# A change to a kernel

A Trainium2 kernel in raw Bass. Each change is traced through the code before it is run; then its result is given, and at the end why.

## The inputs

From the reference program:

~~~python
D_MODEL = 1024
BATCH = 1
SEQ = 256
DEPTH = 1
DEC_BATCH = 8
DEC_SEQ = 4
PAST_LEN = 2048
PAGE_SIZE = 128
D_MIX = D_MODEL
D_ATTN = D_MIX // 2
D_SSM = D_MIX - D_ATTN
HEAD_DIM = 64
N_HEADS = D_ATTN // HEAD_DIM
N_KV_HEADS = 2
GQA_GROUP = N_HEADS // N_KV_HEADS
WINDOW = 128
SSM_GROUP = 16
N_SSM_GROUPS = D_SSM // SSM_GROUP
SSM_STATE = 64
N_EXPERTS = 32
TOP_K = 4
D_FF = D_MODEL
SWIGLU_LIMIT = 7.0
SWIGLU_ALPHA = 1.702
MOE_BLOCK = 128
RMS_EPS = 1e-6
NEG_INF = -1e30
D_KV = N_KV_HEADS * HEAD_DIM
D_IN_PROJ = D_ATTN + 2 * D_KV + D_SSM
kernel_name = 'hymba_swa_sink_s5_moe_step'
~~~

The reference program's inputs, by name, type and shape:

~~~text
x_prompt: float32 [1, 256, 1024]
x_sample: float32 [8, 4, 1024]
cache_k: float32 [1, 8, 128, 2, 64]
cache_v: float32 [1, 8, 128, 2, 64]
state_ssm_re: float32 [1, 8, 32, 64]
state_ssm_im: float32 [1, 8, 32, 64]
norm_mix_g: float32 [1, 1024]
w_in: float32 [1, 1024, 1280]
q_norm_g: float32 [1, 64]
k_norm_g: float32 [1, 64]
attn_sinks: float32 [1, 8]
ssm_lambda_re: float32 [1, 32, 64]
ssm_lambda_im: float32 [1, 32, 64]
ssm_b_re: float32 [1, 32, 64, 16]
ssm_b_im: float32 [1, 32, 64, 16]
ssm_c_re: float32 [1, 32, 16, 64]
ssm_c_im: float32 [1, 32, 16, 64]
ssm_d: float32 [1, 32, 16]
ssm_log_dt: float32 [1, 32]
w_glu: float32 [1, 512, 1024]
b_glu: float32 [1, 1024]
attn_out_norm_g: float32 [1, 512]
ssm_out_norm_g: float32 [1, 512]
w_out: float32 [1, 1024, 1024]
norm_ffn_g: float32 [1, 1024]
w_router: float32 [1, 1024, 32]
b_router: float32 [1, 32]
w_gate_up: float32 [1, 32, 1024, 2048]
b_gate_up: float32 [1, 32, 2048]
w_down: float32 [1, 32, 1024, 1024]
b_down: float32 [1, 32, 1024]
~~~

## The kernel

This version passes the check below. Parts that the changes do not touch are left out, as marked.

~~~python
import numpy as np
import concourse.bass as bass
from concourse import mybir
F32 = mybir.dt.float32
I32 = mybir.dt.int32
U32 = mybir.dt.uint32
ALU = mybir.AluOpType
ACT = mybir.ActivationFunctionType
AX = mybir.AxisListType
P = 128
D = 1024
KT = D // P
NP, NB, NS = 256, 8, 4
NSAMP = NB * NS
# ... lines 15 to 18 left out
HD = 64
NG, SG, SS = 32, 16, 64
ST = NG * SS // P
NE, TOPK = 32, 4
SLOTS = 64
HALF = D // 2
MT = 96
# ... lines 26 to 31 left out
FEW = 32
# ... lines 33 to 44 left out
TT = ((0, P), (P, P), (2 * P, T - 2 * P))
# ... lines 46 to 59 left out
def build(nc, a):
# ... lines 61 to 68 left out
    GU, DN = 0, 65536
# ... lines 70 to 83 left out
    v_tok = sb("v_tok", [3, P], GU + 60672)
# ... lines 85 to 111 left out
    taps = sb("taps", [CT, P], o)
# ... lines 113 to 222 left out
    banks = nc.alloc_psum_tensor("banks", [P, 8 * 512], F32)
    pb = [banks[:, 512 * k:512 * k + 512] for k in range(8)]
# ... lines 225 to 227 left out
    def S(name):
        if name not in sems:
            sems[name] = nc.alloc_semaphore(name)
        return sems[name]
    x_in = [S(f"x_in{h}") for h in range(2)]
    for n in ("par_in cols_in b_in ones_in const_in c_in mask_in cache_in wglu_in wout_in "
              "w1_in late_in out_done "
              "xsq_ready xg_ready sum_ready ms_ready r_mix_ready u_proj un_ready u_ready proj_done proj_free "
              "sq_ready qk_sum vs_ready rq_ready qk_ready v_ready v_turned v_tok_ready "
              "par_dve par_act w1c_ready v_zero_ready v_power bt_turned bt_ready k_ready kd_ready tz_ready "
              "mag4_ready r_scan_ready x_ready x_free hin_ready hlast_ready "
              "y_done y_ready ysq_ready y_poly tanh_ready gelu_ready "
              "score_ready score_used neg_ready exp_done sum_inv p_ready pt_turned pt_ready pv_ready a_part_ready "
              "asq_ready asum_ready qs_ready av_ready ar_ready cleared outA_done xmid_ready "
# ... lines 242 to 289 left out
    def first_gu(sp, x, rows):
        for r in rows:
# ... lines 292 to 322 left out
            x = [expert_at(k, i * 2 + (k + 2)) for k in range(2)]
            dn(x[0], i * 2, 0)
            gu(x[0], i * 2 + 1)
            dn(x[1], i * 2 + 1, 1)
            gu(x[1], i * 2 + 2)
        x = [expert_at(k, NE - 2 + k) for k in range(2)]
        dn(x[0], NE - 4, 0)
        gu(x[0], NE - 3)
        gu(x[1], NE - 2)
        for h in range(2):
            sp.wait_ge(S("dn_used"), (NE - 3) * 4 + 2 * (h + 1))
            if h == 0:
                load_dn(sp, x[1], 0, 1)
        src = a["w_dn"][bass.ds(x[1], 1), 2:4].rearrange("o c p k f -> (o c p k) f").rearrange("(p i) f -> p i f", i=4)
        sp.dma_start(dn_ring[3][:, 0:2], src[:, 0:2]).then_inc(dn_in[3], 16)
        sp.dma_start(dn_ring[3][:, 2:4], src[:, 2:4]).then_inc(S("dn_last"), 16)
    LAST_PARTS = ((0, 3, False), (2, 1, True), (1, 2, True), (3, 0, True))
    def last_pair(c, banks_at):
        return xT[:, c::4], pair[banks_at].rearrange("p (h f) -> p h f", h=2)[:, :, 0:T]
    def vsq(c):
        return (p1, p2)[c // 2][:, c % 2]
    def v_glu(x, c):
        return g_rot[c % 2][:, x]
    def toeplitz_block(sp, j, tau):
        n = P - 32 * tau
        sp.dma_start(Tz[32 * tau:32 * tau + 32].rearrange("p (q j) c -> p q j c", j=4)[:, :, j, 32 * tau:],
                     taps[32 * j:32 * j + 32, :, 0:n]).then_inc(S("tz_ready"), 16)
    def y_piece(copy, j, t, *how):
        rows = slice(32 * t, 32 * t + 32)
        copy(yT[32 * j:32 * j + 32, :, t:T:L], pb[j][rows, 0:CT * NC].rearrange("p (q c) -> p q c", q=CT), *how).then_inc(
            S("y_ready"), 1)
    def gelu_tmp(c):
        return qT[:, c]
    def gelu_square(act, c):
        if c == 0:
            act.wait_ge(S("y_ready"), 16)
        nc.scalar.activation(gelu_tmp(c), yT[:, c], ACT.Square).then_inc(S("ysq_ready"), 1)
    def gelu_tanh(act, c):
        act.wait_ge(S("y_poly"), c + 1)
# ... lines 362 to 367 stand in the diff
            sp.dma_start(xT[:, 4 * h:4 * h + 4, :], a["xT"][:, 4 * h:4 * h + 4, :]).then_inc(x_in[h], 16)
        for c in range(CT):
            sp.dma_start(w_in[:, c], a["w_in"][:, c]).then_inc(wu_in[c], 16)
        for c in range(3):
            sp.dma_start(w_in[:, 4 + 2 * c:6 + 2 * c], a["w_in"][:, 4 + 2 * c:6 + 2 * c]).then_inc(wq_in[c], 16)
        sp.dma_start(cacheK[:], a["cacheK"]).then_inc(S("cache_in"), 16)
        sp.dma_start(cacheV[:], a["cacheV"]).then_inc(S("cache_in"), 16)
        sp.dma_start(w_r[:], a["w_r"]).then_inc(S("late_in"), 16)
        sp.dma_start(b_gu[:], a["b_gu"]).then_inc(S("late_in"), 16)
        sp.dma_start(b_dn[:], a["b_dn"]).then_inc(S("late_in"), 16)
        for d in range(L):
            tau = L - 1 - d
            sp.wait_ge(S("w1c_ready"), d + 1)
            if d == 0:
                sp.wait_ge(S("cleared"), 2)
            for j in range(4):
                for h in range(2):
                    sp.dma_start(W1[32 * tau + SG * h:32 * tau + SG * h + SG, j, :, :, SS * h:SS * h + SS],
                                 W1c[32 * j + SG * h:32 * j + SG * h + SG, d]).then_inc(S("w1_in"), 16)
        sp.wait_ge(S("v_zero_ready"), 6)
        sp.dma_start(mask_p[:], a["mask_p"]).then_inc(S("mask_in"), 16)
        sp.dma_start(mask_s[:], a["mask_s"]).then_inc(S("mask_in"), 16)
        sp.dma_start(w_out[:], a["w_out"][:, 0:CT]).then_inc(S("wout_in"), 16)
        sp.wait_ge(S("qk_ready"), 2)
        sp.wait_ge(S("v_tok_ready"), 3)
        sp.wait_ge(S("v_ready"), 1)
        sp.dma_start(a["new_k"][:], kT[:, P:T]).then_inc(S("out_done"), 16)
        sp.dma_start(a["new_v"][:], vT[:, P:T]).then_inc(S("out_done"), 16)
        sp.wait_ge(S("cache_in"), 32)
        sp.dma_start(a["roll_k"][:], cacheK[:, :, NS:WIN]).then_inc(S("out_done"), 16)
        sp.dma_start(a["roll_v"][:], cacheV[NS:WIN]).then_inc(S("out_done"), 16)
        sp.wait_ge(S("kd_ready"), 2)
        sp.wait_ge(S("cleared"), 4)
        for j in range(4):
            for tau in range(4):
                toeplitz_block(sp, j, tau)
        sp.wait_ge(S("x_ready"), 2)
        sp.dma_start(w_glu[:], a["w_glu"]).then_inc(S("wglu_in"), 16)
        sp.wait_ge(S("asum_ready"), 1)
        first_gu(sp, 0, range(0, 5))
        sp.wait_ge(S("y_done"), 4)
        sp.wait_ge(S("hlast_ready"), 2)
# ... lines 410 to 435 left out
        for k, c in enumerate((0, 2, 1, 3)):
# ... lines 437 to 442 left out
    def _(pe):
# ... lines 444 to 483 left out
        def inputs(half):
            if half == 0:
# ... lines 486 to 490 left out
            for n in range(8):
                t = 8 * half + n
# ... lines 493 to 497 left out
        def kernels():
            pe.wait_ge(S("v_tok_ready"), 3)
# ... lines 500 to 507 left out
            last.then_inc(S("k_ready"), 1)
# ... lines 509 to 516 left out
        def busy(bank, src, n):
            for _ in range(n):
                mm(pb[bank][:, 0:src.shape[1]], ident[:], src, True, True)
        def score(n):
            kind, kv, part = SCORES[n]
            bank = pb[5 + n % 2]
            if n >= 2:
                pe.wait_ge(S("score_used"), n - 1)
            elif n == 0:
                pe.wait_ge(S("proj_free"), 5)
                pe.wait_ge(S("qk_ready"), 2)
            else:
                pe.wait_ge(S("v_ready"), 1)
            rows = slice(HD * kv, HD * kv + HD)
            if kind == "p0":
                for i in range(4):
                    last = mm(bank[:, i * P:(i + 1) * P], qT[rows, i, 0:P], kT[rows, 0:P], True, True)
            elif kind == "p1":
                for i in range(2):
                    last = mm(bank[:, i * 2 * P:(i + 1) * 2 * P], qT[rows, 2 * part + i, P:2 * P], kT[rows, 0:2 * P],
                              True, True)
            elif kind == "s":
                pe.wait_ge(S("qs_ready"), 1)
                pe.wait_ge(S("cache_in"), 32)
                last = mm(bank[:], q_s[rows], cacheK[rows, 4 * part:4 * part + 4, :], True, True)
            else:
                last = mm(bank[:, 0:NSAMP], q_s[rows], kT[rows, NP:T], True, True)
            last.then_inc(S("score_ready"), 1)
        def turn(n):
            kind, kv, part = TURNS[n]
            bank = pb[5 + n % 2]
            if n < 2:
                pe.wait_ge(S("score_used"), 12)
            else:
                pe.wait_ge(S("pt_ready"), n - 1)
            pe.wait_ge(S("p_ready"), {"p0": 1, "p1": 2, "s": 3 + kv, "n": 3 + kv}[kind])
            for i in range(1 if kind == "n" else 4):
                if kind == "p0":
                    src = s_p0[:, 4 * kv + i]
                elif kind == "p1":
                    src = s_p1[:, 4 * kv + i, part * P:(part + 1) * P]
                elif kind == "s":
                    src = s_s[:, kv, (4 * part + i) * WIN:(4 * part + i + 1) * WIN]
                else:
                    src = s_s[:, kv, NB * WIN:]
                m = src.shape[1]
# ... lines 563 to 572 stand in the diff
                at = [PT_AT[k] * P for k, u in enumerate(TURNS) if u[1] == kv]
                if n == 0:
                    last = mm(out, v_tok[:, 0, d], pT[:, at[0]:at[0] + 512], True, True, tile_position=(0, HD * kv))
                elif n == 1:
                    for b in range(2):
                        last = mm(out, v_tok[:, b, d], pT[:, at[1 + b]:at[1 + b] + 512], b == 0, b == 1,
                                  tile_position=(0, HD * kv))
                else:
                    pe.wait_ge(S("cache_in"), 32)
                    for b in range(NB):
                        f = at[3 + b // 4] + (b % 4) * P
                        mm(out[:, 0:P], cacheV[:, b, d], pT[:, f:f + P], b == 0, False, tile_position=(0, HD * kv))
                    last = mm(out[:, 0:P], v_tok[0:NSAMP, 2, d], pT[0:NSAMP, at[5]:at[5] + P], False, True,
                              tile_position=(0, HD * kv))
            last.then_inc(S("pv_ready"), 1)
        def turn_gate_bias():
            pe.wait_ge(S("late_in"), 48)
            pe.wait_ge(S("un_ready"), CT)
            src = b_gu[:].rearrange("p (g b k) -> p b g k", b=2, k=2)
            dst = pb[0].rearrange("p (g i k) -> p i g k", i=2, k=2)
            for i in range(2):
                for b in range(2):
                    last = mm(dst[HD * b:HD * b + HD, i], ident[:, i:P:2], src[:, b], True, True,
                              tile_position=(0, HD * b))
            last.then_inc(S("bias_turned"), 1)
        turn_b(0)
        turn_gate_bias()
        for n in range(6):
            score(n)
        pe.wait_ge(S("vs_ready"), 5)
        for t, (f, n) in enumerate(TT):
            pe.transpose(pb[7][0:n, t * P:(t + 1) * P], vT[:, f:f + n], ident[:]).then_inc(S("v_turned"), 1)
        turn_b(1)
        for n in range(6, 12):
            score(n)
        inputs(0)
        kernels()
# ... lines 610 to 619 stand in the diff
            for k in range(CT):
                last = mm(pb[4 + m % 4][:, 0:T], w_out[:, k, m * P:(m + 1) * P], aT[:, k], k == 0, k == CT - 1)
            last.then_inc(S("outA_done"), 1)
        pe.wait_ge(S("wout_in"), 16)
# ... lines 624 to 629 stand in the diff
        outputs(0)
        pe.wait_ge(S("asq_ready"), 4)
        mm(pb[3][:, 0:T], ones[:], sq_a[:, 0], True, True).then_inc(S("asum_ready"), 1)
        outputs(1)
# ... lines 634 to 640 stand in the diff
            m = n // 2 + CT * (n % 2)
            if n >= 4:
                pe.wait_ge(S("ga_ready" if n % 2 == 0 else "th_glu"), n // 2 - 1)
            for k in range(CT):
                if n == 0:
                    pe.wait_ge(S("gelu_ready"), k + 1)
                last = mm(pb[n % 4][:, 0:T], w_glu[:, k, m * P:(m + 1) * P], yT[:, k], k == 0, k == CT - 1)
            last.then_inc(S("glu_done"), 1)
        pe.wait_ge(S("xmid_ready"), KT)
        for c in range(CT - 1):
            pe.wait_ge(S("ssq_ready"), c + 1)
            mm(pb[4][:, 0:T], ones[:], vsq(c), c == 0, False)
        pe.wait_ge(S("late_in"), 48)
        pe.wait_ge(S("xmid_ready"), KT)
        for i in range(2):
            for q in range(4):
                last = mm(pb[6][NE * q:NE * q + NE, i * P:(i + 1) * P],
                          b_dn[:].rearrange("p (e k) -> p k e", k=KT)[:, 2 * q + i], ident[:], True, True,
                          tile_position=(0, NE * q))
        last.then_inc(S("bias_turned"), 1)
        def router_part(h):
            def square(q):
                pe.wait_ge(S("x2sq_ready"), 4 * h + q + 1)
                return mm(pb[4][NE * q:NE * q + NE, 0:T], ones[:, 0:NE], x2sq[:, q], h == 0, h == 1,
                          tile_position=(0, NE * q))
            def logit(q):
                k, g = 4 * h + q, (q + 1) % 4
                pe.wait_ge(S("xn_ready"), k + 1)
                return mm(pb[7][NE * g:NE * g + NE, 0:T], w_r[:, k], xg[:, k], h == 0, h == 1, tile_position=(0, NE * g))
            if h == 0:
                pe.wait_ge(S("sv_ready"), 1)
            for q in range(3):
                square(q)
            for q in range(3):
                logit(q)
            square(3).then_inc(S("x2sum_ready"), 1)
            last = logit(3)
            if h == 1:
                last.then_inc(S("logits_ready"), 1)
# ... lines 680 to 694 left out
        def fold_rows(bank, src, n):
            for t, (f, w) in enumerate(MTS):
                last = mm(pb[bank][0:w, t * n:(t + 1) * n], src[:, f:f + w], fold[:, 0:n], True, True)
            last.then_inc(S("logits_ready"), 1)
        for u in range(6):
            t, half = u // 2, u % 2
# ... lines 701 to 705 left out
            for k in range(4):
                last = pe.transpose(pb[XB[u]][0:n, k * P:(k + 1) * P], xg[:, 4 * half + k, f:f + n], ident[:])
# ... lines 708 to 774 left out
        def turn_hidden(w):
            for part, copied in enumerate(("g_copied", "l_copied")):
# ... lines 777 to 789 left out
        def combine_last():
# ... lines 791 to 793 left out
            for c, banks_at, added in LAST_PARTS:
                for h in range(2):
                    q = 2 * h + c // 2
                    rows = slice(FEW * q, FEW * q + FEW)
                    last = mm(pair[banks_at][:, 512 * h:512 * h + T], ye_s[rows, (c % 2) * P:(c % 2 + 1) * P], gT_s[rows],
# ... lines 799 to 850 left out
        def combine(p, w, s, kind, halves=(0, 1)):
# ... lines 852 to 857 left out
            for half in halves:
                if half and kind != "mid":
                    pe.wait_ge(S("acc_done"), p * 4 + 2)
                if kind != "few":
                    for n in range(2):
                        c = 2 * n + half
                        if half and kind == "mid":
                            pe.wait_ge(S("acc_done"), p * 4 + (n + 1))
                        for h in range(2):
                            rows = slice(SLOTS * h, SLOTS * h + SLOTS)
                            last = mm(pb[(2, 6)[n] + h][:, 0:T], ye[rows, c * P:(c + 1) * P], gT[rows], True, kind == "mid")
                        if kind == "mid":
                            last.then_inc(S("comb_done"), 1)
                if kind != "mid":
                    for n in range(2):
                        for q in (n, n + 2):
                            rows = slice(FEW * q, FEW * q + FEW)
                            last = mm(pb[(2, 6)[n] + q // 2][:, 0:T], ye_s[rows, half * P:(half + 1) * P], gT_s[rows],
                                      kind == "few", True, tile_position=(FEW * q, 0))
                        last.then_inc(S("comb_done"), 1)
        def gate_bias(halves):
            pe.wait_ge(S("gT_ready"), 1)
            pe.wait_ge(S("bias_ready"), 2)
            for i in halves:
                for n in range(2):
                    if i:
                        pe.wait_ge(S("acc_done"), n + 1)
                    for h in range(2):
                        q = 2 * h + n
                        rows = slice(NE * q, NE * q + NE)
                        last = mm(pb[(2, 6)[n] + h][:, 0:T], bdnT[rows, i * P:(i + 1) * P], gT[rows], True, True,
                                  tile_position=(NE * q, 0))
                    last.then_inc(S("comb_done"), 1)
        def expert(p, w, s, kind, before, after, j, fill):
# ... lines 892 to 905 left out
            for half, rows in enumerate((range(4, second), range(second, 8))):
                if before == "bias":
                    gate_bias((half,))
                else:
                    combine(p, w_before, s_before, before, (half,))
                gate_up(p, w, s, kind, rows)
# ... lines 912 to 967 left out
    def _(act):
        A = nc.scalar.activation
# ... lines 970 to 973 left out
        for x, src in enumerate(("c_re", "c_im")):
# ... lines 975 to 1002 left out
        HALVES = [(slice(HD * h, HD * h + HD), slice(SG * h, SG * h + SG)) for h in range(2)]
        act.wait_ge(S("cleared"), 1)
        A(V[:, :, 0, 0], cT[:, 0], ACT.Copy).then_inc(S("v_zero_ready"), 1)
        A(V[:, :, 1, 0], cT[:, 1], ACT.Copy, scale=-1.0).then_inc(S("v_zero_ready"), 1)
        for x, sign in ((0, 1.0), (1, -1.0)):
            for rows, c in HALVES:
                A(v16[0][rows, :, x], cT[rows, x, :, c], ACT.Copy, scale=sign).then_inc(S("v_zero_ready"), 1)
        def place_power(d):
            act.wait_ge(S("v_power"), d + 1)
            for rows, c in HALVES:
                A(V[rows, :, :, d + 1, c], v16[(d + 1) % 2][rows], ACT.Copy).then_inc(S("v_zero_ready"), 1)
        def scan_factors():
            act.wait_ge(S("b_in"), 17)
            act.wait_ge(S("const_in"), 96)
            act.wait_ge(S("mag4_ready"), 1)
            for t in range(ST):
                last = A(r_scan[:, t], wide(scan_pat[:, 0:T:L], 1, 2), ACT.Copy, scale=mag4[:, t:t + 1])
            last.then_inc(S("r_scan_ready"), 1)
        scan_factors()
        def place_inputs(j):
            act.wait_ge(S("un_ready"), CT)
            rows = slice(32 * j, 32 * j + 32)
            for tau in range(L):
                A(U4[32 * tau:32 * tau + 32, j], uN[rows, :, tau], ACT.Copy).then_inc(S("u_ready"), 1)
        for i in range(5):
            act.wait_ge(S("proj_done"), i + 1)
            bank = pb[5 + i % 2][:, 0:T]
            if i:
                act.wait_ge(S("qk_sum"), i)
            A(qsq[:], bank, ACT.Square).then_inc(S("sq_ready"), 1)
            A(qT[:, i] if i < 4 else kT[:], bank, ACT.Copy, scale=col(C_GQ if i < 4 else C_GK)).then_inc(
                S("proj_free"), 1)
            if i < 4:
                place_inputs(i)
                if i:
                    place_power(i - 1)
        for heads in (slice(0, CT), slice(CT, CT + 1)):
            rsqrt(vv[:, heads], vv[:, heads], vv[:, heads], [("vs_ready", heads.stop)], "rq_ready")
        place_power(3)
        def place_b(x):
            act.wait_ge(S("bt_turned"), x + 1)
            if x == 0:
                act.wait_ge(S("cleared"), 3)
            for h in range(2):
                A(bT[SS * h:SS * h + SS, x].rearrange("p q (j h c) -> p h (q j) c", h=2, c=SG)[:, h],
                  pb[4][0:SS].rearrange("p (j h c) -> p h j c", h=2, c=SG)[:, h], ACT.Copy).then_inc(S("bt_ready"), 1)
        place_b(0)
        act.wait_ge(S("bias_turned"), 1)
# ... lines 1051 to 1056 stand in the diff
                pieces = [(s_p0[:, i], i) for i in range(8)]
            elif n == 1:
                pieces = [(s_p1[:, i], 8 + i) for i in range(8)]
            else:
                pieces = [(s_s[:, n - 2], 14 + n)]
            act.wait_ge(S("neg_ready"), 1 if n < 2 else 2)
            for k, (ap, i) in enumerate(pieces):
                last = A(ap, ap, ACT.Exp, bias=st_neg[:, i:i + 1], accum_out=st_sum[:, i:i + 1])
            last.then_inc(S("exp_done"), 1)
        def weights(n):
            if n == 0:
                pieces = [(s_p0[:, i], i) for i in range(8)]
            elif n == 1:
                pieces = [(s_p1[:, i], 8 + i) for i in range(8)]
            else:
                pieces = [(s_s[:, n - 2], 14 + n)]
            act.wait_ge(S("sum_inv"), min(n, 2) + 1)
            for ap, i in pieces:
                last = A(ap, ap, ACT.Copy, scale=st_sum[:, i:i + 1])
            last.then_inc(S("p_ready"), 1)
        def sink_part(cols_of):
            A(st_snk[:, cols_of], st_snk[:, cols_of], ACT.Exp).then_inc(S("exp_done"), 1)
        def place_weights(n):
            act.wait_ge(S("pt_turned"), n + 1)
            kind = TURNS[n][0]
            rows, width = (NSAMP, P) if kind == "n" else (P, 512)
            A(pT[0:rows, PT_AT[n] * P:PT_AT[n] * P + width], pb[5 + n % 2][0:rows, 0:width], ACT.Copy).then_inc(
                S("pt_ready"), 1)
        softmax_part(0)
        sink_part(slice(0, 8))
        softmax_part(1)
# ... lines 1088 to 1098 stand in the diff
        weights(3)
        for n in range(6, 12):
            place_weights(n)
        act.wait_ge(S("tz_ready"), 16 * 16)
# ... lines 1103 to 1109 stand in the diff
                last = A(aT[:, i, n * P:n * P + w], rows[:, i], ACT.Copy, scale=col(C_GATT + i))
            last.then_inc(S("a_part_ready"), 1)
            if n == 2:
                A(sq_a[:, :, n * P:n * P + w], rows, ACT.Square).then_inc(S("asq_ready"), 1)
        for j in range(4):
            act.wait_ge(S("y_done"), j + 1)
            for t in range(2):
                y_piece(A, j, t, ACT.Copy)
            if j == 0:
                rsqrt(v_rot[:, 0], v_rot[:, 0], v_rot[:, 0], [("av_ready", 1)], "ar_ready")
        for c in range(CT):
            gelu_square(act, c)
        for c in range(CT):
            gelu_tanh(act, c)
        for c in range(CT):
            act.wait_ge(S("glu_done"), 2 * c + 1)
            if c >= 2:
                act.wait_ge(S("s_ready"), c - 1)
            A(v_glu(0, c), pb[(2 * c) % 4][:, 0:T], ACT.Identity, scale=0.5, bias=col(C_BA + c)).then_inc(S("ga_ready"), 1)
            act.wait_ge(S("glu_done"), 2 * c + 2)
            A(v_glu(1, c), pb[(2 * c + 1) % 4][:, 0:T], ACT.Tanh, scale=0.25, bias=col(C_BG + c)).then_inc(S("th_glu"), 1)
            if c:
                act.wait_ge(S("s_ready"), c)
                A(vsq(c - 1), uT[:, c - 1], ACT.Square).then_inc(S("ssq_ready"), 1)
        load_log_exp()
        act.wait_ge(S("s_ready"), CT)
        A(vsq(CT - 1), uT[:, CT - 1], ACT.Square).then_inc(S("ssq_ready"), 1)
        rsqrt(v_rot[:, 0], v_rot[:, 0], v_rot[:, 0], [("sv_ready", 1)], "sr_ready")
        for k in range(KT):
            act.wait_ge(S("x2_ready"), k + 1)
            if k == 4:
                act.wait_ge(S("x2sum_ready"), 1)
            if k == 0:
                act.wait_ge(S("sn_ready"), CT)
            A(x2sq[:, k % 4], xT[:, k], ACT.Square).then_inc(S("x2sq_ready"), 1)
        act.wait_ge(S("x2sum_ready"), 2)
        A(sumT[:], pb[4][:, 0:T], ACT.Copy).then_inc(S("r2sum_ready"), 1)
        rsqrt(rt[0:MT], rt[0:MT], rt[0:MT], [("x2v_ready", 2)], "rt_ready")
        act.wait_ge(S("bias_turned"), 2)
        A(bdnT[:], pb[6][:, 0:2 * P], ACT.Copy).then_inc(S("bias_ready"), 1)
        XB = (0, 1, 2, 3, 6, 7)
        act.wait_ge(S("outB_done"), KT)
        for u in range(6):
# ... lines 1153 to 1155 left out
            half = x_tok[u // 2][0:MT, (u % 2) * HALF:(u % 2 + 1) * HALF]
            A(half.rearrange("p (s i f) -> p s f i", i=GU_ROWS, f=P),
              pb[XB[u]][0:MT, :].rearrange("p (s f i) -> p s f i", i=GU_ROWS, f=P), ACT.Copy,
# ... lines 1159 to 1162 left out
        def act_gathered(g):
            act.wait_ge(S("gathered"), g + 1)
            A(gath[:], pb[5][:], ACT.Copy).then_inc(S("gath_ready"), 1)
        def act_turned(g):
            act.wait_ge(S("xe_turned"), g + 1)
            A(xe[:].rearrange("p c h s -> p (c h s)"), pb[6][:], ACT.Copy).then_inc(S("xe_ready"), 1)
        def act_gates(b):
            act.wait_ge(S("g_turned"), b + 1)
            A(gT[:], pb[7][:, 0:T], ACT.Copy).then_inc(S("gT_ready"), 1)
        def act_gate(e):
            act.wait_ge(S("g_acc"), e + 1)
            A(blocks_out(raw[:, 0]), blocks_in(pb[0]), ACT.Copy).then_inc(S("g_copied"), 1)
# ... lines 1175 to 1177 left out
        def act_result(p):
            act.wait_ge(S("dn_used"), p * 4 + 4)
            A(ye[:], pb[4][:], ACT.Copy, scale=0.5).then_inc(S("ye_ready"), 1)
        def act_gathered_s(g):
            act.wait_ge(S("gather_s"), g * 2 + 1)
            A(gath_s[:], pb[7][:, 0:2 * P], ACT.Copy).then_inc(S("copied_s"), 1)
        def act_turned_s(g):
            act.wait_ge(S("gather_s"), g * 2 + 2)
            A(xe_s[:].rearrange("p c q s -> p (c q s)"), pb[7][:, 2 * P:4 * P], ACT.Copy).then_inc(S("copied_s"), 1)
        def act_gates_s(s):
            act.wait_ge(S("g_turned_s"), s + 1)
            A(gT_s[:], pb[6][:, 0:T], ACT.Copy).then_inc(S("gT_s_ready"), 1)
        def act_raw_s(p):
            act.wait_ge(S("gu_used"), p * 8 + 8)
            A(blocks_out(raw_s[:]), blocks_in(pb[5]), ACT.Copy).then_inc(S("raw_s_ready"), 1)
# ... lines 1193 to 1195 left out
        def act_result_s(p):
            act.wait_ge(S("dn_used"), p * 4 + 4)
            A(ye_s[:], pb[7][:, 0:2 * P], ACT.Copy, scale=0.5).then_inc(S("ye_s_ready"), 1)
# ... lines 1199 to 1246 left out
        for n in (1, 3):
            act.wait_ge(S("comb_done"), 4 * NE + (n + 1))
            two, summed = last_pair(*LAST_PARTS[n][:2])
            A(two, summed, ACT.Copy).then_inc(S("tail_done"), 1)
# ... lines 1251 to 1264 left out
    def _(dve):
        X = nc.vector
# ... lines 1267 to 1282 left out
        link(X.scalar_tensor_tensor(out=ta, in0=tb, scalar=-TWO_PI_HI, in1=ta, op0=ALU.mult, op1=ALU.add))
        link(X.scalar_tensor_tensor(out=ta, in0=tb, scalar=-TWO_PI_LO, in1=ta, op0=ALU.mult, op1=ALU.add))
# ... lines 1285 to 1297 left out
        X.scalar_tensor_tensor(out=ta, in0=are, scalar=-1.0, in1=l_re, op0=ALU.add, op1=ALU.mult)
        X.scalar_tensor_tensor(out=ang, in0=are, scalar=-1.0, in1=l_im, op0=ALU.add, op1=ALU.mult)
# ... lines 1300 to 1336 left out
                dve.wait_ge(S("v_zero_ready"), 6 + 2 * (d - 1))
            n = 2 * ST * SG
            o1, o2 = [c[:].rearrange("p t x c -> p (t x c)")[:, 0:n].rearrange("p (t x c) -> p t x c", t=ST, x=2)
                      for c in (c1, c2)]
            src, dst = v16[d % 2][:], v16[(d + 1) % 2][:]
            X.tensor_tensor(o1, src, wide(wide(a_st[:, 0], 2, 2), 3, SG), ALU.mult)
            link(X.tensor_tensor(o2, src, wide(wide(a_st[:, 1], 2, 2), 3, SG), ALU.mult))
            X.tensor_tensor(dst[:, :, 0], o1[:, :, 0], o2[:, :, 1], ALU.add)
            X.tensor_tensor(dst[:, :, 1], o1[:, :, 1], o2[:, :, 0], ALU.subtract).then_inc(S("v_power"), 1)
        def powers(tab, first, m, n):
            src = tab[:, :, :, first:first + n]
            k = first + m - 1
            o1, o2 = t1[:, :, :, 0:n], t2[:, :, :, 0:n]
            re = wide(wide(tab[:, 0, :, k], 1, 2), 3, n)
            im = wide(wide(tab[:, 1, :, k], 1, 2), 3, n)
            X.tensor_tensor(o1, src, re, ALU.mult)
            link(X.tensor_tensor(o2, src, im, ALU.mult))
            d = slice(first + m, first + m + n)
            X.tensor_tensor(tab[:, 0, :, d], o1[:, 0], o2[:, 1], ALU.subtract)
            link(X.tensor_tensor(tab[:, 1, :, d], o1[:, 1], o2[:, 0], ALU.add))
        def start_tables():
            X.memset(e_tab[:, 0, :, 0], 1.0)
            X.memset(e_tab[:, 1, :, 0], 0.0)
            X.memset(f_tab[:, 0, :, 0], 1.0)
            X.memset(f_tab[:, 1, :, 0], 0.0)
            link(X.tensor_copy(e_tab[:, :, :, 1], p_tab[:, :, :, 2]))
        def middle_tables():
            link(X.tensor_copy(f_tab[:, :, :, 1], e_tab[:, :, :, 8]))
        def sample_start():
            dve.wait_ge(S("mag4_ready"), 1)
            link(X.tensor_tensor(a_four[:], p_tab[:, :, :, 2], wide(mag4[:], 1, 2), ALU.mult))
            o1 = c1[:].rearrange("p t x c -> p (t x c)")[:, 0:2 * ST * NB].rearrange("p (t x b) -> p t x b", t=ST, x=2)
            o2 = c2[:].rearrange("p t x c -> p (t x c)")[:, 0:2 * ST * NB].rearrange("p (t x b) -> p t x b", t=ST, x=2)
            dve.wait_ge(S("const_in"), 96)
            X.tensor_tensor(o1, h0[:], wide(wide(a_four[:, 0], 2, 2), 3, NB), ALU.mult)
            link(X.tensor_tensor(o2, h0[:], wide(wide(a_four[:, 1], 2, 2), 3, NB), ALU.mult))
            X.tensor_tensor(a_h0[:, :, 0], o1[:, :, 0], o2[:, :, 1], ALU.subtract)
            link(X.tensor_tensor(a_h0[:, :, 1], o1[:, :, 1], o2[:, :, 0], ALU.add))
        def angle_table(half):
# ... lines 1376 to 1383 stand in the diff
                return wide(f_tab[:, x, tiles], 3, 8)
            def fast(x):
                return wide(e_tab[:, x, tiles, 0:8], 2, 8)
            o1, o2 = [grid8(c[:].rearrange("p t x c -> p (t x c)")[:, 0:8 * PC].rearrange("p (t c) -> p t c", t=8))
                      for c in (c1, c2)]
            X.tensor_tensor(grid8(E[:, 0, tiles]), slow(0), fast(0), ALU.mult)
            X.tensor_tensor(o1, slow(1), fast(1), ALU.mult)
            X.tensor_tensor(grid8(E[:, 1, tiles]), slow(1), fast(0), ALU.mult)
            link(X.tensor_tensor(o2, slow(0), fast(1), ALU.mult))
            X.tensor_tensor(grid8(E[:, 0, tiles]), grid8(E[:, 0, tiles]), o1, ALU.subtract)
            link(X.tensor_tensor(grid8(E[:, 1, tiles]), grid8(E[:, 1, tiles]), o2, ALU.add))
        def recur(half):
            tiles = slice(8 * half, 8 * half + 8)
            x = four.rearrange("p (t f) -> p t f", t=8)[:, :, 0:2 * NC].rearrange("p t (x c) -> p t x c", x=2)
            cos, sin = wide(E[:, 0, tiles], 2, 2), wide(E[:, 1, tiles], 2, 2)
            dve.wait_ge(S("x_ready"), half + 1)
            if half:
                dve.wait_ge(S("hlast_ready"), 1)
            else:
                dve.wait_ge(S("v_zero_ready"), 6 + 2 * L)
# ... lines 1404 to 1411 stand in the diff
            if half == 0:
                dve.wait_ge(S("r_scan_ready"), 1)
            link(X.tensor_tensor_scan(G_rot[:].rearrange("p t x c -> p (t x c)"),
                                      r_scan[:, tiles].rearrange("p t x c -> p (t x c)"),
                                      w_rot[:].rearrange("p t x c -> p (t x c)"), 0.0, ALU.mult, ALU.add))
            if half == 0:
                weight_sums(7, slice(16, 18))
            g = G_rot[:, :, :, 0:PC]
            X.tensor_tensor(c1[:], g, cos, ALU.mult)
            link(X.tensor_tensor(c2[:], g, sin, ALU.mult))
            m, e = PC - 1, slice(PC - 1, PC)
            X.tensor_copy(Hin[:, tiles, :, PC:NC], h0[:, tiles])
            X.tensor_tensor(Hin[:, tiles, 0, 1:PC], c1[:, :, 0, 0:m], c2[:, :, 1, 0:m], ALU.subtract)
            X.tensor_tensor(Hin[:, tiles, 1, 1:PC], c1[:, :, 1, 0:m], c2[:, :, 0, 0:m], ALU.add).then_inc(S("hin_ready"), 1)
            X.tensor_tensor(h_last[:, tiles, 0, 0:1], c1[:, :, 0, e], c2[:, :, 1, e], ALU.subtract)
            X.tensor_tensor(h_last[:, tiles, 1, 0:1], c1[:, :, 1, e], c2[:, :, 0, e], ALU.add)
            X.tensor_copy(h_last[:, tiles, :, 1:NB + 1], G_rot[:, :, :, PC:NC]).then_inc(S("hlast_ready"), 1)
        def skip_selector():
            link(X.tensor_reduce(c_sel[:], ident[:].rearrange("p (j c) -> p c j", j=4), AX.X, ALU.add))
            link(X.tensor_tensor(d_sel[:], wide(cols[:, C_D:C_D + CT], 2, 32), wide(c_sel[:], 1, CT), ALU.mult))
        def weight_sums(done, part):
            dve.wait_ge(S("exp_done"), done)
            link(X.tensor_tensor(st_sum[:, part], st_sum[:, part], st_snk[:, part], ALU.add))
            X.reciprocal(st_sum[:, part], st_sum[:, part]).then_inc(S("sum_inv"), 1)
        def masked_scores(n):
            kind, kv, part = SCORES[n]
            bank = pb[5 + n % 2]
            dve.wait_ge(S("score_ready"), n + 1)
            if n == 0:
                dve.wait_ge(S("mask_in"), 32)
            sc = HD ** -0.5
            if kind == "p0":
                ops = [(s_p0[:, 4 * kv + i], bank[:, i * P:(i + 1) * P], mask_p[:, P:2 * P], 4 * kv + i) for i in range(4)]
            elif kind == "p1":
                ops = [(s_p1[:, 4 * kv + 2 * part + i], bank[:, i * 2 * P:(i + 1) * 2 * P], mask_p[:],
                        8 + 4 * kv + 2 * part + i) for i in range(2)]
            elif kind == "s":
                f = part * 512
                ops = [(s_s[:, kv, f:f + 512], bank[:], mask_s[:, f:f + 512], 16 + 3 * kv + part)]
            else:
                ops = [(s_s[:, kv, NB * WIN:], bank[:, 0:NSAMP], mask_s[:, NB * WIN:], 18 + 3 * kv)]
# ... lines 1453 to 1470 left out
        def norm_finish(bank, dst, n, eps, ready, signal):
            dve.wait_ge(S(ready), 1)
            X.tensor_scalar(dst, pb[bank][:, 0:T], 1 / n, eps, ALU.mult, ALU.add).then_inc(S(signal), 1)
# ... lines 1474 to 1479 left out
            X.scalar_tensor_tensor(out=yT[:, c], in0=gelu_tmp(c), scalar=1.0, in1=yT[:, c], op0=ALU.add,
                                   op1=ALU.mult).then_inc(S("gelu_ready"), 1)
        def xmid(m):
            dve.wait_ge(S("outA_done"), m + 1)
            if m:
                dve.wait_ge(S("xmid_ready"), m)
            link(X.tensor_tensor(v_rot[:, 1], pb[4 + m % 4][:, 0:T], v_rot[:, 0], ALU.mult))
            X.tensor_tensor(xT[:, m], xT[:, m], v_rot[:, 1], ALU.add).then_inc(S("xmid_ready"), 1)
        def head_mean(i):
            dve.wait_ge(S("qk_sum"), i + 1)
            X.scalar_tensor_tensor(out=vv[:, i], in0=pb[(7, 4, 7, 4, 7)[i]][:, 0:T], scalar=1 / HD, in1=ms[:],
                                   op0=ALU.mult, op1=ALU.add).then_inc(S("vs_ready"), 1)
        dve.wait_ge(S("ms_ready"), 2)
        power(0)
        powers(p_tab, 0, 1, 1)
        powers(p_tab, 1, 1, 1)
        head_mean(0)
        power(1)
        head_mean(1)
        start_tables()
        powers(e_tab, 1, 1, 1)
        power(2)
        powers(e_tab, 1, 2, 2)
        head_mean(2)
        powers(e_tab, 1, 4, 4)
        power(3)
        middle_tables()
        powers(f_tab, 1, 1, 1)
        head_mean(3)
        powers(f_tab, 1, 2, 2)
        powers(f_tab, 1, 4, 3)
        angle_table(0)
        head_mean(4)
        dve.wait_ge(S("rq_ready"), 1)
        X.tensor_tensor(qT[:], qT[:], vv[:, 0:CT], ALU.mult).then_inc(S("qk_ready"), 1)
        dve.wait_ge(S("rq_ready"), 2)
        X.tensor_tensor(kT[:], kT[:], vv[:, CT], ALU.mult).then_inc(S("qk_ready"), 1)
        dve.wait_ge(S("proj_done"), 6)
        X.tensor_tensor(vT[:], pb[6][:, 0:T], r_mix[:], ALU.mult).then_inc(S("v_ready"), 1)
# ... lines 1519 to 1535 stand in the diff
        X.tensor_tensor(sq_a[:, 0], sq_a[:, 0], sq_a[:, 1], ALU.add)
        link(X.tensor_tensor(sq_a[:, 2], sq_a[:, 2], sq_a[:, 3], ALU.add))
        X.tensor_tensor(sq_a[:, 0], sq_a[:, 0], sq_a[:, 2], ALU.add).then_inc(S("asq_ready"), 1)
        for j in range(4):
            dve.wait_ge(S("y_done"), j + 1)
            for t in range(2, 4):
                y_piece(X.tensor_copy, j, t)
            if j == 0:
                norm_finish(3, v_rot[:, 0], DS, EPS, "asum_ready", "av_ready")
        dve.wait_ge(S("ar_ready"), 1)
        xmid(0)
        for c in range(CT):
            gelu_poly(c)
        for c in range(CT):
            gelu_end(c)
        for m in range(1, KT):
            xmid(m)
        for c in range(CT):
            dve.wait_ge(S("ga_ready"), c + 1)
            dve.wait_ge(S("th_glu"), c + 1)
            X.scalar_tensor_tensor(out=uT[:, c], in0=v_glu(1, c), scalar=1.0, in1=v_glu(0, c), op0=ALU.add,
                                   op1=ALU.mult).then_inc(S("s_ready"), 1)
            dve.wait_ge(S("s_ready"), c + 1)
            X.tensor_scalar(aT[:, c], uT[:, c], col(C_GSSM + c), None, ALU.mult).then_inc(S("sn_ready"), 1)
        norm_finish(4, v_rot[:, 0], DS, 4 * EPS, "ssum_ready", "sv_ready")
        X.tensor_reduce(fold[:], ident[:].rearrange("p (j c) -> p c j", j=4), AX.X, ALU.add)
        X.memset(pos[:], -1.0)
        X.memset(list_f[:], 0.0)
        X.memset(list_shift[:], 0.0)
        X.memset(one_row[:], 1.0)
        X.tensor_copy(iota2[:, 0], iota[:, 0:SLOTS])
        r = 2
        X.tensor_copy(rank_at[:, 0:2], iota[:, 0:2])
        for kind in ("many", "mid", "few"):
            at = [p for p in range(2, NE) if KINDS[p] == kind]
            while at:
                step = at[1] - at[0] if len(at) > 1 else 1
                n = next((m for m in range(1, len(at)) if at[m] != at[0] + m * step), len(at))
                X.tensor_copy(rank_at[:, at[0]:at[n - 1] + 1:step], iota[:, r:r + n])
# ... lines 1575 to 1584 left out
        M = slice(0, MT)
# ... lines 1586 to 1616 left out
        link(X.scalar_tensor_tensor(out=Q, in0=pb[4][M, 0:3 * NE].rearrange("p (t e) -> p t e", t=3), scalar=1.0,
                                    in1=sel[M], op0=ALU.add, op1=ALU.mult))
# ... lines 1619 to 1641 left out
        def hidden(p, w, s, x):
# ... lines 1643 to 1645 left out
            for part, dst in enumerate((hg, hl)):
# ... lines 1647 to 1662 left out
        def hidden_s(s, passes, x):
# ... lines 1664 to 1666 left out
            for part, dst in enumerate((hg_s, hl_s)):
# ... lines 1668 to 1681 left out
        def accumulate(b):
            for n, c in enumerate((0, 2, 1, 3)):
# ... lines 1684 to 1695 left out
        link(X.scalar_tensor_tensor(out=key[:], in0=cnt[:], scalar=float(SLOTS), in1=ids, op0=ALU.mult, op1=ALU.subtract))
# ... lines 1697 to 1807 left out
    def _(pool):
# ... lines 1809 to 1818 left out
        pool.wait_ge(S("kd_ready"), 1)
        G.tensor_tensor(taps[:, :, 0:32], taps[:, :, 0:32], d_sel[:], ALU.add).then_inc(S("kd_ready"), 1)
        pool.wait_ge(S("hlast_ready"), 2)
# ... lines 1822 to 1851 left out
def layout(x):
# ... lines 1853 to 1862 left out
    def parameter(v):
        states = v.reshape(ST, P).T
        rows = np.repeat(v.reshape(CT, 8, SS), SG, axis=1)
        return np.concatenate([states, rows.transpose(1, 0, 2).reshape(P, CT * SS)], 1)
    b_raw = np.zeros((P, 2, CT, 2, SS), np.float32)
    c_mat = np.zeros((2, 2, SS, ST, 2, SG), np.float32)
    for n, (b, c) in enumerate((("ssm_b_re", "ssm_c_re"), ("ssm_b_im", "ssm_c_im"))):
# ... lines 1870 to 1924 left out
~~~

## The check

Each version is built for the chip and then run in the instruction-level simulator with its race detector on. The run must end, and the outputs must be finite and agree with the reference within bounds. A version can fail by a data race, a semaphore race, a deadlock, NaN or inf, wrong values, a read of memory that it has not written, or a refusal by the build. The simulator fills memory that was never written with NaN and refuses most reads of bytes that still belong to an earlier tile. The race detector takes semaphore waits and drains, with what follows from them, as order. Queue order serves between TensorE's matmuls and transposes, except in the row-tile case below; on another engine it does not order a compute instruction's write after an earlier compute instruction's read, whatever the distance. It also counts as data races, when nothing orders them, two engines on one PSUM bank and 32-partition quadrant, reads included; two matmuls from different row tiles of one tiling mode into one bank and quadrant; and two Pool instructions in which different Q7 cores both read or both write the same 16 partitions, the cores being counted from each operand's start partition. A wait on an engine's compute instruction covers its earlier compute instructions. Most reads of SBUF or PSUM bytes last written under another tensor's name are refused, padding included.

## Change 1, to the kernel above

~~~diff
--- before.py
+++ after.py
@@ -362,6 +362,7 @@
         nc.scalar.activation(gelu_tmp(c), gelu_tmp(c), ACT.Tanh, scale=GELU_C).then_inc(S("tanh_ready"), 1)
     block = nc.Block()
     block.__enter__()
+    VALUES_AT = (4, 7, 5)
     @block.sync
     def _(sp):
         for h in range(2):
@@ -563,10 +564,10 @@
                 last = pe.transpose(bank[0:m, i * P:(i + 1) * P], src, ident[:])
             last.then_inc(S("pt_turned"), 1)
         def values(n):
-            bank = pb[5 + n % 2]
-            pe.wait_ge(S("pt_ready"), 12)
-            if n == 2:
-                pe.wait_ge(S("a_part_ready"), 1)
+            bank = pb[VALUES_AT[n]]
+            pe.wait_ge(S("pt_ready"), (2, 6, 12)[n])
+            if n == 1:
+                pe.wait_ge(S("kd_ready"), 1)
             for kv in range(2):
                 out = bank[HD * kv:HD * kv + HD, :]
                 d = slice(HD * kv, HD * kv + HD)
@@ -610,10 +611,13 @@
         for n in range(2):
             turn(n)
         inputs(1)
-        for n in range(2, 12):
+        for n in range(2, 6):
             turn(n)
-        for n in range(3):
-            values(n)
+        values(0)
+        values(1)
+        for n in range(6, 12):
+            turn(n)
+        values(2)
         def out_a(m):
             if m >= 4:
                 pe.wait_ge(S("xmid_ready"), m - 3)
@@ -624,6 +628,8 @@
         pe.wait_ge(S("tz_ready"), 16 * 16)
         pe.wait_ge(S("a_part_ready"), 3)
         out_a(0)
+        pe.wait_ge(S("asq_ready"), 3)
+        out_a(1)
         pe.wait_ge(S("x_free"), 2)
         pe.wait_ge(S("v_zero_ready"), 6 + 2 * L)
         pe.wait_ge(S("hin_ready"), 2)
@@ -634,7 +640,7 @@
         outputs(2)
         pe.wait_ge(S("av_ready"), 1)
         outputs(3)
-        for m in range(1, KT):
+        for m in range(2, KT):
             out_a(m)
         pe.wait_ge(S("wglu_in"), 16)
         for n in range(2 * CT):
@@ -1051,6 +1057,9 @@
         A(b_gu[:], pb[0][:], ACT.Copy).then_inc(S("bias_ready"), 1)
         act.wait_ge(S("qk_ready"), 1)
         A(q_s[:].rearrange("p (i q) -> p i q", i=CT), qT[:, :, NP:T], ACT.Copy).then_inc(S("qs_ready"), 1)
+        act.wait_ge(S("v_turned"), 3)
+        for t, (f, n) in enumerate(TT):
+            A(v_tok[0:n, t], pb[7][0:n, t * P:(t + 1) * P], ACT.Copy).then_inc(S("v_tok_ready"), 1)
         place_b(1)
         def softmax_part(n):
             if n == 0:
@@ -1088,11 +1097,11 @@
         sink_part(slice(8, 16))
         weights(0)
         weights(1)
-        act.wait_ge(S("k_ready"), 1)
-        A(taps[:].rearrange("p q c -> p (q c)"), pb[7], ACT.Copy).then_inc(S("kd_ready"), 1)
         softmax_part(2)
         softmax_part(3)
         sink_part(slice(16, 18))
+        act.wait_ge(S("k_ready"), 1)
+        A(taps[:].rearrange("p q c -> p (q c)"), pb[7], ACT.Copy).then_inc(S("kd_ready"), 1)
         for n in range(6):
             place_weights(n)
         weights(2)
@@ -1103,7 +1112,7 @@
         for n in range(3):
             act.wait_ge(S("pv_ready"), n + 1)
             w = P if n < 2 else NSAMP
-            rows = pb[5 + n % 2][:, 0:4 * w].rearrange("p (i q) -> p i q", i=4)
+            rows = pb[VALUES_AT[n]][:, 0:4 * w].rearrange("p (i q) -> p i q", i=4)
             if n < 2:
                 A(sq_a[:, :, n * P:n * P + w], rows, ACT.Square).then_inc(S("asq_ready"), 1)
             for i in range(CT):
@@ -1376,8 +1385,6 @@
             tiles = slice(8 * half, 8 * half + 8)
             if half == 0:
                 dve.wait_ge(S("u_ready"), 16)
-            else:
-                dve.wait_ge(S("hlast_ready"), 1)
             def grid8(ap):
                 return ap.rearrange("p t (a b) -> p t a b", a=8)
             def slow(x):
@@ -1404,8 +1411,6 @@
             X.tensor_tensor(c1[:], x[:, :, :, 0:PC], cos, ALU.mult)
             X.tensor_tensor(c2[:], x[:, :, :, 0:PC], sin, ALU.mult)
             X.tensor_tensor(w_rot[:, :, :, PC:NC], x[:, :, :, PC:NC], a_h0[:, tiles], ALU.add).then_inc(S("x_free"), 1)
-            if half == 0:
-                weight_sums(4, slice(8, 16))
             dve.wait_ge(S("x_free"), half + 1)
             X.tensor_tensor(w_rot[:, :, 0, 0:PC], c1[:, :, 0], c2[:, :, 1], ALU.add)
             link(X.tensor_tensor(w_rot[:, :, 1, 0:PC], c1[:, :, 1], c2[:, :, 0], ALU.subtract))
@@ -1519,17 +1524,15 @@
         for n in range(6):
             masked_scores(n)
         maxima_prompt()
-        dve.wait_ge(S("v_turned"), 3)
-        for t, (f, n) in enumerate(TT):
-            X.tensor_copy(v_tok[0:n, t], pb[7][0:n, t * P:(t + 1) * P]).then_inc(S("v_tok_ready"), 1)
         for n in range(6, 12):
             masked_scores(n)
         maxima_sample()
         skip_selector()
         weight_sums(2, slice(0, 8))
         sample_start()
+        weight_sums(4, slice(8, 16))
+        angle_table(1)
         recur(0)
-        angle_table(1)
         recur(1)
         dve.wait_ge(S("hlast_ready"), 2)
         dve.wait_ge(S("asq_ready"), 3)
~~~

### Trace

1. Hunks in order.
 - `VALUES_AT = (4, 7, 5)` is defined before the engine blocks.
 - `values(n)`: bank `pb[5 + n % 2]` becomes 4, 7, 5. The `pt_ready` wait becomes 2, 6, 12. The `a_part_ready` wait at n=2 goes, and `kd_ready` 1 is awaited at n=1.
 - PE order becomes turns 2..5, values 0 and 1, turns 6..11, values 2.
 - `out_a(1)` (bank 5) moves up behind `asq_ready` 3; the loop starts at 2.
 - ACT takes the three `v_tok` copies out of `pb[7]` (`v_turned`, `v_tok_ready`), before `place_b(1)`.
 - The ACT copy of `pb[7]` into `taps` moves after the sample softmax.
 - The ACT read of the value banks follows `VALUES_AT`.
 - DVE: `angle_table(1)` loses its `hlast_ready` wait and moves before `recur(0)`. `weight_sums(4, ...)` leaves `recur(0)` and stands before it. The `v_tok` copies are removed.

2. `VALUES_AT` is a plain Python tuple, bound before the PE and ACT functions run; nothing else depends on it.

3. Bank 4 for `values(0)`: who touched it last? `head_mean` read it on DVE (i=1, 3), and the PE waited `vs_ready` 5. ACT's `place_b(1)` reads `pb[4][0:SS]`. It stands before `place_weights(0)` on ACT, and `pt_ready` >= 2 counts `place_weights(0)` and `(1)`. A wait on an ACT instruction covers its earlier ones, so this closes. `recur` reads `four`, whose definition is left out; the bodies of `inputs` and `outputs` are left out in part. `y_piece` reads outputs from `pb[j]`, j=0..3.

4. Bank 7 for `values(1)`: the last writer is `kernels()` on the PE, and the last reader is ACT's `taps` copy, which raises `kd_ready` to 1. The wait for `kd_ready` 1 covers it. Can another increment meet that wait? Pool's increment comes after `pool.wait_ge(S("kd_ready"), 1)`, so the first is always ACT's. No semaphore race.

5. Bank 5 for `values(2)`: turn 10 used bank 5 and turn 11 bank 6; `pt_ready` 12 means both were copied. `values(0)` no longer lies in bank 5, so the old `a_part_ready` wait has nothing left to protect.

6. Are the weights there when read? ACT does `place_weights(0..5)` before `weights(2)`, which raises `p_ready` to 3. A turn of kind "s" or "n" needs 3 or 4, so the first six turns must be p0 and p1: two of p0 (one per kv) and four of p1. `values(1)` at `pt_ready` 6 therefore has all four p1 pieces. For `values(0)`, `pt_ready` 2 suffices if turns 0 and 1 are the p0 pair. `TURNS` is left out; `at[0]` being p0 for each kv fits that order. Do later placements overwrite slots of `pT`? The old version read every slot after `pt_ready` 12, so `PT_AT` gives live pieces distinct places. Turns 6..11 cannot destroy what values 0 and 1 read.

7. Accumulation in the new banks: each group's first matmul has start True (`b == 0`, or True alone). kv=0 writes partitions 0..63 and kv=1 64..127, hence different quadrants. The PSUM page of the Trainium skill gives the clear as bank × written quadrants, so one kv's clear spares the other. For n=1 all 512 columns are begun by b=0.

8. PE/ACT progress around the turns. ACT: weights 0, weights 1, softmax 2, softmax 3, sink, taps copy, place 0..5, weights 2, weights 3, place 6..11. PE: scores, `inputs(0)`, `kernels`, turns 0, 1, `inputs(1)`, turns 2..5, values 0 (2), values 1 (6), turn 6 (`pt_ready` 5, `p_ready` 3 or more). The taps copy needs `k_ready`, raised before turn 0. Softmax 2 needs `neg_ready` 2 from DVE's `maxima_sample`, which needs scores only. `weights(2)` needs `sum_inv` 3, from `weight_sums(7, ...)` in `recur(0)`. That needs `exp_done` 7 (ACT before the taps copy) and `x_ready` 1 from `inputs(0)`. No cycle.

9. `exp_done` 4: softmax 0, sink, softmax 1 and sink all precede `weights(0)` on ACT. So DVE's `weight_sums(4)` needs nothing from `weights(0)`, and `weights(1)` gets `sum_inv` 2 earlier than before. The three increments keep their order 0:8, 8:16, 16:18.

10. Does Pool still see `d_sel`? Its printed wait is `kd_ready` 1. ACT raises that after `weights(1)`, which waited `sum_inv` 2 from DVE, after `skip_selector`. Ordered. The SP's `kd_ready` 2 is likewise only later.

11. `v_tok` on ACT. `v_turned` 3 follows scores 0..5 on the PE. Scores need `score_used` from DVE, and "s" scores need `qs_ready`, raised just before the ACT wait. `turn_b(1)` follows the transposes and its consumer `place_b(1)` follows the copies, so no circle appears in the printed lines. ACT may read PSUM and write SBUF. The shapes are 128, 128 and 32 rows, and later readers of block 2 use `v_tok[0:NSAMP]`, the 32 rows written. The PE reuses `pb[7]` in `kernels()` after `v_tok_ready` 3; SP awaits 3 too.

12. Could the earlier `v_tok` write hit a previous tenant of `GU + 60672`? The allocation list is left out. The transposes stand behind score 1's `v_ready` wait, so DVE's projection work and the PE's matmuls are covered. DVE after that runs only `masked_scores` and `maxima_prompt` before the old position, with buffers still live. No printed tenant conflicts.

13. Lost order by removing the DVE copies: DVE next waits `score_ready` 7, a PE instruction after the transposes. `new_k` and `new_v` have their own `qk_ready` 2 and `v_ready` 1 waits.

14. `angle_table(1)` writes `c1`, `c2`, last read in `sample_start`. Queue order does not order a write after a read on DVE. The last reader there is the linked `a_h0[:, :, 1]`; `link` is left out, but its use before every dependent read shows it as signal and wait, which covers the `a_h0[:, :, 0]` read before it. `weight_sums` follows with another link.

15. Then `recur(0)` writes `c1`, `c2`, whose readers are the two subtract/add lines into `E`; the final one is linked, so both are done. The tables `e_tab`, `f_tab` were completed before `angle_table(0)`. `recur(0)` reads tiles 0..7 of `E`, the new writes are tiles 8..15.

16. `recur(1)` now follows `recur(0)` directly, writing `c1`, `c2`, `G_rot`, `w_rot`. Its own `if half: dve.wait_ge(S("hlast_ready"), 1)` waits on the last instruction of `recur(0)`, covering all its reads. Inside `recur`, the `x_free` wait still separates the `w_rot` writes and `c1`/`c2` reads without the removed `weight_sums`.

17. `out_a(0)` on bank 4: `a_part_ready` 3 covers ACT's reads of banks 4 and 7. `out_a(1)` on bank 5: after the third `a_part_ready`, ACT still runs the n=2 `Square` from bank 5, which raises `asq_ready` to 3. The new wait is for that. DVE's fourth increment waits 3 first, so no mixed increments. `wout_in` and `aT` are ready, and `xmid(1)` waits `outA_done` 2. `out_a(2)` and `out_a(3)` take banks 6 and 7, whose readers `pt_ready` 12 and `a_part_ready` 3 cover.

18. Forecast: no fault found. The riskiest new access is `out_a(1)` writing bank 5 beside ACT's square of the sample values, closed by `pe.wait_ge(S("asq_ready"), 3)`; next is `angle_table(1)` overwriting `c1`/`c2`, closed by the link in `sample_start`. The remaining doubt lies in the unprinted memory map and `TURNS`.

Verdict before the run: it passes the check (chance of passing: 84 in 100).

### Result

The version passed the check. It also gave the right result on a Trainium2 chip.

## Why change 1 passed

A near version failed with a data race:

~~~text
PsumBankConflict: PSUM bank conflict (core 0): PE WRITE(banks) and the earlier Activation READ(banks) both use PSUM bank 5, partitions 0-31, and nothing orders them: the earlier instruction is Activation instruction #164 and engine PE is only synchronized with Activation instructions through #163.
Prior Instruction I-3473 : ACT Activation out=[dt.float32@sq_a_61_set+256:[[1152, 128], [288, 4], [1, 32]]] in=[dt.float32@banks_set+2560:[[4096, 128], [1, 128]], 0, 1, 0] func=ActivationFunctionType.Square  update:S[asq_ready]++1
[cut]
~~~

From that version to this one:

~~~diff
--- before.py
+++ after.py
@@ -629,4 +629,5 @@
         pe.wait_ge(S("a_part_ready"), 3)
         out_a(0)
+        pe.wait_ge(S("asq_ready"), 3)
         out_a(1)
         pe.wait_ge(S("x_free"), 2)
~~~

The tightest spot is PSUM bank 5. `VALUES_AT = (4, 7, 5)` puts the sample values there, and `out_a(1)`, now issued right after `out_a(0)`, writes `pb[4 + m % 4]`, which is bank 5 for m=1.

In its third trip ACT reads bank 5 twice over: the four `aT` copies, the last raising `a_part_ready` to 3, and after them `A(sq_a[:, :, n * P:n * P + w], rows, ACT.Square)`, which raises `asq_ready` to 3. So `pe.wait_ge(S("a_part_ready"), 3)` covers the copies and not the square. `pe.wait_ge(S("asq_ready"), 3)` covers it.

The near version lacks only that line. Its message names the pair: PE's write against Activation instruction #164, a `Square` with `update:S[asq_ready]++1`, bank 5, partitions 0-31, PE being synchronized only through #163. That #163 is the last `aT` copy is likely, since the copy stands just before the square.

The rule comes from the message, and the PSUM page of the Trainium skill agrees: two engines on one bank and quadrant need an order between them, reads included. In the kernel before the change, `out_a(1)` came after `pe.wait_ge(S("asq_ready"), 4)`, and DVE raises the fourth only after its own wait for 3.

The trace in hindsight. Step 17 decided it: it saw that `a_part_ready` 3 leaves ACT's n=2 `Square` on bank 5 open and that the new `asq_ready` wait closes it, exactly the pair in the near version's message. Recounted, the bank numbers, `pt_ready` 2, 6, 12, `p_ready`, `sum_inv` and `kd_ready` counts agree with the printed code. 

Step 6 inferred the order of `TURNS` and the slots of `PT_AT`, step 12 the tenants near `v_tok`, and step 14 the action of `link`; all rest on left-out lines. The pass finds no fault there in the simulator, and the chip's right result was reported separately.

To carry over. When a matmul is moved earlier onto a PSUM bank that ACT still reads, find ACT's last read of that bank and check that the wait covers that very instruction, not only an earlier one of the same trip.
